# A change to a kernel

A Trainium2 kernel in Tile for eight cores. Each change is traced through the code before it is run; then its result is given, and at the end why.

## The inputs

From the reference program:

~~~python
D_MODEL = 1024
BATCH = 1
SEQ = 1024
DEPTH = 1
CHUNK = 64
D_MIX = D_MODEL
D_POOL = D_MIX // 2
POOL_WINDOWS = (2, 4, 8, 16)
N_POOL_GROUPS = len(POOL_WINDOWS)
POOL_GROUP = D_POOL // N_POOL_GROUPS
D_SGU = D_MIX - D_POOL
SGU_HEADS = 4
SGU_HEAD_DIM = D_SGU // SGU_HEADS
SGU_BLOCK = 128
D_IN = D_POOL + 2 * D_SGU
PEER_HEADS = 8
N_KEYS = 128
N_EXPERTS = N_KEYS * N_KEYS
PEER_TOPK = 16
D_QUERY = 256
D_HALF = D_QUERY // 2
PEER_TOKEN_BLOCK = 128
EPS = 1e-6
kernel_name = "hybrid_pool_sgu_peer_block"
_drawn_inputs = setup_float32
def setup_float32(seed: int = 0) -> dict:
    key = jax.random.key(0)
    ks = jax.random.split(key, 16)
    f32 = jnp.float32
    L, D = DEPTH, D_MODEL
    x = jax.random.normal(ks[0], (BATCH, SEQ, D), f32)
    norm1_g = 1.0 + 0.02 * jax.random.normal(ks[1], (L, D), f32)
    w_in = jax.random.normal(ks[2], (L, D, D_IN), f32) * D ** -0.5
    pool_w = jax.random.normal(ks[3], (L, N_POOL_GROUPS, POOL_GROUP, POOL_GROUP), f32) * POOL_GROUP ** -0.5
    pool_scale = 1.0 + 0.02 * jax.random.normal(ks[4], (L, D_POOL), f32)
    sgu_norm_g = 1.0 + 0.02 * jax.random.normal(ks[5], (L, D_SGU), f32)
    sgu_w = jax.random.normal(ks[6], (L, SGU_HEADS, SGU_BLOCK, SGU_BLOCK), f32) * SGU_BLOCK ** -0.5
    sgu_b = 1.0 + 0.02 * jax.random.normal(ks[7], (L, SGU_HEADS, SGU_BLOCK), f32)
    w_out = jax.random.normal(ks[8], (L, D_MIX, D), f32) * D_MIX ** -0.5
    norm2_g = 1.0 + 0.02 * jax.random.normal(ks[9], (L, D), f32)
    peer_wq = jax.random.normal(ks[10], (L, D, PEER_HEADS * D_QUERY), f32) * D ** -0.5
    peer_keys = jax.random.normal(ks[11], (L, 2, PEER_HEADS, N_KEYS, D_HALF), f32) * D_HALF ** -0.5
    peer_u = jax.random.normal(ks[12], (L, N_EXPERTS, D), f32) * D ** -0.5
    peer_v = jax.random.normal(ks[13], (L, N_EXPERTS, D), f32) * PEER_HEADS ** -0.5
    final_g = 1.0 + 0.02 * jax.random.normal(ks[14], (D,), f32)
    return {"x": x, "norm1_g": norm1_g, "w_in": w_in, "pool_w": pool_w,
            "pool_scale": pool_scale, "sgu_norm_g": sgu_norm_g, "sgu_w": sgu_w,
            "sgu_b": sgu_b, "w_out": w_out, "norm2_g": norm2_g, "peer_wq": peer_wq,
            "peer_keys": peer_keys, "peer_u": peer_u, "peer_v": peer_v,
            "final_g": final_g}
def setup_float32(seed=0):
    import zlib
    import numpy as np
    out = dict(_drawn_inputs(seed))
    spreads = {}
    factors = {'pool_scale': 11.663,
     'sgu_norm_g': 17.765,
     'sgu_b': 16.108,
     'norm2_g': 9.971,
     'final_g': 8.182}
    for name, (base, spread) in spreads.items():
        noise = np.random.default_rng([zlib.crc32(name.encode()), seed]).standard_normal(out[name].shape)
        drawn = base * np.exp(spread * noise) if base else spread * noise
        out[name] = __import__('jax').numpy.asarray(drawn.astype(out[name].dtype))
    for name, factor in factors.items():
        out[name] = (out[name] * factor).astype(out[name].dtype)
    return out
def setup_inputs():
    return {k: jnp.asarray(v).astype(jnp.bfloat16) for k, v in setup_float32(0).items()}
~~~

## The kernel

This version passes the check below. Parts that the changes do not touch are left out, as marked.

~~~python
# ... lines 1 to 3 stand in the diff
import concourse.tile as tile
from concourse import mybir
P = 128
ALL = [list(range(8))]
AF = mybir.ActivationFunctionType
OP = mybir.AluOpType
AX = mybir.AxisListType
F32 = mybir.dt.float32
BF = mybir.dt.bfloat16
I32 = mybir.dt.int32
NEG = -3.0e38
WINDOWS = (2, 4, 8, 16)
def input_shard_spec():
    c = ("core_a", "core_b", "hbm")
    return {"peer_wq": (None, None, c), "peer_keys": (None, None, c, None, None)}
def _bands():
    main = np.zeros((8, P, 4, P), np.float32)
    halo = np.zeros((8, 16, 4, P), np.float32)
    for c in range(8):
        for g, w in enumerate(WINDOWS):
            for t in range(P):
                pos = c * P + t
                n = min(pos + 1, w)
                for s in range(t - n + 1, t + 1):
                    if s >= 0:
                        main[c, s, g, t] += 1.0 / n
                    else:
                        halo[c, 16 + s, g, t] += 1.0 / n
                main[c, t, g, t] -= 1.0
    b = ml_dtypes.bfloat16
    return main.reshape(8, P, 512).astype(b), halo.reshape(8, 16, 512).astype(b)
def kernel(tc: tile.TileContext, ins: dict, outs: list) -> None:
    nc = tc.nc
    out = outs[0]
    b16 = ml_dtypes.bfloat16
    x = ins["x"][0]
    w_in, w_out, wq = ins["w_in"][0], ins["w_out"][0], ins["peer_wq"][0]
    u_tab, v_tab = ins["peer_u"][0], ins["peer_v"][0]
    band_np, halo_np = _bands()
    band_d = nc.inline_tensor(band_np, name="band_c")
    bhalo_d = nc.inline_tensor(halo_np, name="bhalo_c")
    ident_d = nc.inline_tensor(np.eye(P, dtype=np.float32).astype(b16), name="ident_c")
    iota_i_d = nc.inline_tensor(np.tile(np.arange(P, dtype=np.int32), (P, 1)), name="iotai_c")
    TB, GT = 16, 32
    NS = 32
    ND = P - NS
    iota_e_d = nc.inline_tensor(
        np.tile(np.repeat(np.arange(P, dtype=np.float32), TB), (P, 1)).astype(b16), name="iotae_c")
# ... lines 52 to 55 left out
                sel_np[r * 16 + a, s, s * 16 + a] = 1.0
    sel_d = nc.inline_tensor(sel_np.reshape(P, 8 * P).astype(b16), name="sel_c")
    pid = nc.sync.partition_id()
    with (
        tc.sbuf_pool(name="mem", bufs=1) as mem,
        tc.psum_pool(name="ps", bufs=2) as pp,
    ):
        sizes = {F32: 4, I32: 4, BF: 2}
        cursor = {"E1": 152 * 1024, "L1": 168 * 1024, "G": 190 * 1024}
        limit = {"E1": 190 * 1024, "L1": 184 * 1024, "G": 212832}
        def at(off, shape, dt, name):
            return mem.tile(shape, dt, name=name, offset=off)
        def in_(region, shape, dt, name):
            n = int(np.prod(shape[1:])) * sizes[dt]
            off = cursor[region]
            cursor[region] = off + (n + 31) // 32 * 32
            assert cursor[region] <= limit[region], (region, name)
            return mem.tile(shape, dt, name=name, offset=off)
        x_own = in_("E1", [P, 1024], BF, "x_own")
        x_halo = in_("E1", [16, 1024], BF, "x_halo")
        ident = in_("G", [P, P], BF, "ident")
        nc.sync.dma_start(out=ident[:], in_=ident_d[:, :])
        nc.sync.dma_start(out=x_own[:], in_=x[bass.ds(pid * P, P), :])
        nc.sync.dma_start(out=x_halo[:], in_=x[bass.ds((pid * P + 1008) % 1024, 16), :])
        vecs = in_("G", [24, P], BF, "vecs")
        nc.scalar.dma_start(out=vecs[0:8, :], in_=ins["norm1_g"][0].rearrange("(a b) -> a b", b=P))
        nc.scalar.dma_start(out=vecs[8:16, :], in_=ins["norm2_g"][0].rearrange("(a b) -> a b", b=P))
        nc.scalar.dma_start(out=vecs[16:20, :], in_=ins["pool_scale"][0].rearrange("(a b) -> a b", b=P))
        nc.scalar.dma_start(out=vecs[20:24, :], in_=ins["sgu_norm_g"][0].rearrange("(a b) -> a b", b=P))
        w_in_s = at(114688, [P, 8, 1536], BF, "w_in_s")
        for k in range(8):
            nc.sync.dma_start(out=w_in_s[:, k, :], in_=w_in[k * P:(k + 1) * P, :])
        band = in_("E1", [P, 512], BF, "band")
        bhalo = in_("E1", [16, 512], BF, "bhalo")
        nc.sync.dma_start(out=band[:], in_=band_d[bass.ds(pid, 1), :, :].rearrange("a p f -> (a p) f"))
        nc.sync.dma_start(out=bhalo[:], in_=bhalo_d[bass.ds(pid, 1), :, :].rearrange("a p f -> (a p) f"))
        pool_w = in_("E1", [P, 4, P], BF, "pool_w")
        nc.sync.dma_start(out=pool_w[:], in_=ins["pool_w"][0].rearrange("g c d -> c g d"))
        sgu_w = in_("E1", [P, 4, P], BF, "sgu_w")
        nc.sync.dma_start(out=sgu_w[:], in_=ins["sgu_w"][0].rearrange("h i j -> i h j"))
        sgu_b = in_("E1", [P, 512], BF, "sgu_b")
        nc.sync.dma_start(
            out=sgu_b[:], in_=ins["sgu_b"][0].rearrange("h i -> (h i)").unsqueeze(0).to_broadcast([P, 512]))
        w_out_s = at(139264, [P, 8, 1024], BF, "w_out_s")
        w_out_v = w_out.rearrange("(k p) n -> p k n", p=P)
        for k in range(0, 8, 2):
# ... lines 102 to 108 stand in the diff
        for i in range(0, 8, 2):
            nc.sync.dma_start(out=u_h[0][:, i:i + 2, :], in_=u_v[:, i:i + 2, :])
        iota_i = in_("G", [P, P], I32, "iota_i")
        mhalf = in_("G", [P, 1], F32, "mhalf")
        nc.gpsimd.memset(mhalf[:], -0.5)
        def rstd_of(ss, n, rows, nm, lo=0):
            ms = in_("G", [P, 1], F32, nm + "_ms")
            nc.vector.tensor_scalar(ms[lo:lo + rows, :], ss, 1.0 / n, 1e-6, OP.mult, OP.add)
            r = in_("G", [P, 1], F32, nm + "_r")
            nc.gpsimd.tensor_tensor(r[lo:lo + rows, :], ms[lo:lo + rows, :], mhalf[lo:lo + rows, :], OP.pow)
            return r[lo:lo + rows, :]
        warm = in_("E1", [P, 512], BF, "warm")
        nc.vector.memset(warm[:], 0.0)
        wg = in_("E1", [P, 1], F32, "wg")
        nc.scalar.activation(wg[:], warm[:, 0:1], AF.Gelu_apprx_tanh)
        for n in range(18):
            pw = pp.tile([P, 512], F32, name="pw", tag="g")
            nc.tensor.matmul(pw[:], warm[:, 0:P], warm[:], start=True, stop=True)
        pt = pp.tile([P, 1024], BF, name="pt", tag="tr")
        nc.tensor.transpose(pt[:, 0:24], vecs[:], ident[0:24, 0:24])
        vcol = in_("G", [P, 24], F32, "vcol")
        nc.vector.tensor_copy(vcol[:], pt[:, 0:24])
        g1, g2, psc, gsg = vcol[:, 0:8], vcol[:, 8:16], vcol[:, 16:20], vcol[:, 20:24]
        junk = in_("E1", [P, 1024], BF, "junk")
        ss1 = in_("E1", [P, 2], F32, "ss1")
        nc.scalar.activation(junk[:], x_own[:], AF.Square, accum_out=ss1[:, 0:1])
        nc.scalar.activation(junk[0:16, :], x_halo[:], AF.Square, accum_out=ss1[0:16, 1:2])
        r1 = rstd_of(ss1[:, 0:1], 1024.0, P, "n1")
        r1h = rstd_of(ss1[0:16, 1:2], 1024.0, 16, "n1h")
        xn = in_("E1", [P, 1024], BF, "xn")
        xnh = in_("E1", [16, 1024], BF, "xnh")
        nc.vector.tensor_scalar(xn[:], x_own[:], r1, None, OP.mult)
        nc.vector.tensor_scalar(xnh[:], x_halo[:], r1h, None, OP.mult)
        xnT = in_("E1", [P, 8, 144], BF, "xnT")
        pt = pp.tile([P, 1024], BF, name="pt", tag="tr")
        for k in range(8):
            nc.tensor.transpose(pt[:, k * P:(k + 1) * P], xn[:, k * P:(k + 1) * P], ident[:])
        for k in (0, 4):
            nc.vector.tensor_tensor(
                xnT[:, k:k + 4, 0:P], pt[:, k * P:(k + 4) * P].rearrange("p (k t) -> p k t", t=P),
                g1[:, k:k + 4].unsqueeze(2).to_broadcast([P, 4, P]), OP.mult)
        pt = pp.tile([P, 1024], BF, name="pt", tag="tr")
        for k in range(8):
            nc.tensor.transpose(pt[:, k * 16:(k + 1) * 16], xnh[:, k * P:(k + 1) * P], ident[0:16, 0:16])
        nc.vector.tensor_tensor(
            xnT[:, :, P:144], pt[:, 0:128].rearrange("p (k t) -> p k t", t=16),
            g1.unsqueeze(2).to_broadcast([P, 8, 16]), OP.mult)
        for n in range(6):
            pw = pp.tile([P, 512], F32, name="pw", tag="g")
            nc.tensor.matmul(pw[:], warm[:, 0:P], warm[:], start=True, stop=True)
        pa = pp.tile([P, 512], F32, name="pa", tag="a")
        pv = pp.tile([P, 512], F32, name="pv", tag="b")
        pu = pp.tile([P, 512], F32, name="pu", tag="a")
        ph = pp.tile([P, 512], F32, name="ph", tag="b")
        for k in range(8):
            st, sto = k == 0, k == 7
            nc.tensor.matmul(pv[:], xnT[:, k, 0:P], w_in_s[:, k, 1024:1536], start=st, stop=sto)
            nc.tensor.matmul(pa[:], xnT[:, k, 0:P], w_in_s[:, k, 0:512], start=st, stop=sto)
            nc.tensor.matmul(ph[0:16, :], xnT[:, k, P:144], w_in_s[:, k, 0:512], start=st, stop=sto)
        for n in range(4):
# ... lines 169 to 175 stand in the diff
        a_s = in_("E1", [P, 512], BF, "a_s")
        ah_s = in_("E1", [16, 512], BF, "ah_s")
        nc.vector.tensor_copy(a_s[:], pa[:])
        nc.vector.tensor_copy(ah_s[:], ph[0:16, :])
        uT = in_("E1", [P, 512], F32, "uT")
        nc.scalar.activation(uT[:], pu[:], AF.Gelu_apprx_tanh)
        abT = in_("E1", [P, 8, P], BF, "abT")
        pd = pp.tile([P, 512], F32, name="pd", tag="a")
        for g in range(4):
            sl = slice(g * P, (g + 1) * P)
            nc.tensor.matmul(pd[:, sl], a_s[:, sl], band[:, sl], start=True, stop=False)
            nc.tensor.matmul(pd[:, sl], ah_s[:, sl], bhalo[:, sl], start=False, stop=True)
        dT = in_("E1", [P, 512], BF, "dT")
        nc.scalar.copy(dT[:], pd[:])
        py = pp.tile([P, 512], F32, name="py", tag="b")
        for g in range(4):
            sl = slice(g * P, (g + 1) * P)
            nc.tensor.matmul(py[:, sl], pool_w[:, g, :], dT[:, sl], start=True, stop=True)
        nc.vector.tensor_tensor(
            abT[:, 0:4, :], py[:].rearrange("p (g t) -> p g t", t=P),
            psc.unsqueeze(2).to_broadcast([P, 4, P]), OP.mult)
        st6 = in_("E1", [P, 6], F32, "st6")
        mv = in_("E1", [P, 2], F32, "mv")
        nc.vector.bn_stats(st6[:], vg[:])
        nc.vector.bn_aggr(mv[:], st6[:])
        rv = rstd_of(mv[:, 1:2], 1.0, P, "nv")
        vn = in_("E1", [P, 512], BF, "vn")
        nc.vector.tensor_scalar(vn[:], vg[:], mv[:, 0:1], rv, OP.subtract, OP.mult)
        wsT = in_("E1", [P, 4, P], BF, "wsT")
        pt = pp.tile([P, 1024], BF, name="pt", tag="tr")
        for h in range(4):
            nc.tensor.transpose(pt[:, h * P:(h + 1) * P], sgu_w[:, h, :], ident[:])
        nc.vector.tensor_copy(wsT[:].rearrange("p h i -> p (h i)"), pt[:, 0:512])
        nc.vector.memset(wsT[64:128, :, 0:64], 0.0)
        pg = pp.tile([P, 512], F32, name="pg", tag="a")
        for h in range(4):
            sl = slice(h * P, (h + 1) * P)
            nc.tensor.matmul(pg[:, sl], vn[:, sl], wsT[:, h, :], start=True, stop=True)
        gt = in_("E1", [P, 512], F32, "gt")
        for h in range(4):
            sl = slice(h * P, (h + 1) * P)
            nc.vector.scalar_tensor_tensor(gt[:, sl], pg[:, sl], gsg[:, h:h + 1], sgu_b[:, sl], OP.mult, OP.add)
        nc.vector.tensor_tensor(abT[:, 4:8, :].rearrange("p h t -> p (h t)"), gt[:], uT[:], OP.mult)
        h_s = in_("G", [P, 1024], F32, "h_s")
        ss2 = in_("E1", [P, 2], F32, "ss2")
        ph0 = pp.tile([P, 512], F32, name="ph0", tag="a")
        ph1 = pp.tile([P, 512], F32, name="ph1", tag="b")
        for phn, n in ((ph0, 0), (ph1, 1)):
            for k in range(4):
                nc.tensor.matmul(phn[:], abT[:, k, :], w_out_s[:, k, n * 512:(n + 1) * 512], start=k == 0, stop=False)
        for phn, n in ((ph0, 0), (ph1, 1)):
            for k in range(4, 8):
                nc.tensor.matmul(phn[:], abT[:, k, :], w_out_s[:, k, n * 512:(n + 1) * 512], start=False, stop=k == 7)
        for n, phn in enumerate((ph0, ph1)):
            sl = slice(n * 512, (n + 1) * 512)
            nc.vector.tensor_tensor(h_s[:, sl], phn[:], x_own[:, sl], OP.add)
            nc.scalar.activation(junk[:, sl], h_s[:, sl], AF.Square, accum_out=ss2[:, n:n + 1])
        ss2t = in_("E1", [P, 1], F32, "ss2t")
# ... lines 234 to 240 stand in the diff
            nc.vector.tensor_scalar(xb[:, sl], h_s[:, sl], r2, None, OP.mult)
            for k in range(4):
                nc.tensor.transpose(pts[n][:, k * P:(k + 1) * P], xb[:, (n * 4 + k) * P:(n * 4 + k + 1) * P], ident[:])
        nc.vector.tensor_tensor(
            xbT[:, 0:4, :], pts[0][:, 0:512].rearrange("p (k t) -> p k t", t=P),
            g2[:, 0:4].unsqueeze(2).to_broadcast([P, 4, P]), OP.mult)
        for k in range(4):
            nc.scalar.activation(xbT[:, 4 + k, :], pts[1][:, k * P:(k + 1) * P], AF.Copy, scale=g2[:, 4 + k:5 + k])
# ... lines 249 to 261 stand in the diff
        pt = pp.tile([P, 1024], BF, name="pt", tag="tr")
        for j in range(2):
            nc.tensor.transpose(pt[:, j * P:(j + 1) * P], keys[:, j, :], ident[:])
        nc.vector.tensor_copy(keysT[:].rearrange("p a b -> p (a b)"), pt[:, 0:256])
        uT_s = at(32 * 1024, [P, 8, 2048], BF, "uT_s")
        def u_transpose(i):
            pt = pp.tile([P, 1024], BF, name="pt", tag="tr")
            for k in range(8):
                nc.tensor.transpose(pt[:, k * P:(k + 1) * P], u_h[i // 8][:, i % 8, k * P:(k + 1) * P], ident[:])
            eng = nc.scalar.copy if i % 3 else nc.vector.tensor_copy
# ... lines 272 to 278 stand in the diff
                remote_sem=sems[0], repeat="R p f -> S p R f")
            cc.wait_inc(sems[0], inc, acquire=[xall[:]])
            def after_exchange(dst):
                nc.gpsimd.tensor_copy(dst, xall[0:1, 0:dst.shape[1], 0, 0:2])
            after_exchange(iota_i[0:1, 0:4].rearrange("p (a b) -> p a b", b=2).bitcast(BF)[:, :, 0:2])
            after_exchange(u_h[1][0:1, 0:8:2, 0:2])
            after_exchange(iota_e[0:1, 0:1, 0:2])
            after_exchange(v_s[0:1, 0:16:4, 0:2])
            after_exchange(sel[0:1, 0:1, 0:2])
            after_exchange(fg[0:1, 0:2].unsqueeze(1))
            nc.sync.dma_start(out=xs_d[:, :], in_=xs[ND:P, :])
            nc.sync.dma_start(out=iota_i[:], in_=iota_i_d[:, :])
            for i in range(0, 8, 2):
                nc.sync.dma_start(out=u_h[1][:, i:i + 2, :], in_=u_v[:, 8 + i:10 + i, :])
            nc.sync.dma_start(out=iota_e[:].rearrange("p a b -> p (a b)"), in_=iota_e_d[:, :])
            for i in range(0, 16, 4):
                nc.sync.dma_start(out=v_s[:, i:i + 4, :], in_=v_v[:, i:i + 4, :])
            nc.sync.dma_start(out=sel[:].rearrange("p a b -> p (a b)"), in_=sel_d[:, :])
            nc.sync.dma_start(out=fg[:], in_=ins["final_g"][:].unsqueeze(0).to_broadcast([P, 1024]))
            qT = at(152 * 1024, [P, 2, 1024], BF, "qT")
            for hf in range(2):
                for p in range(2):
                    pq = pp.tile([P, 512], F32, name="pq", tag="a" if p else "b")
                    for k in range(8):
                        nc.tensor.matmul(pq[:], wq_s[:, k, p * P:(p + 1) * P], xall[:, hf * 4:hf * 4 + 4, k, :],
                                         start=k == 0, stop=k == 7)
                    nc.scalar.copy(qT[:, p, hf * 512:(hf + 1) * 512], pq[:])
            sc = at(156 * 1024, [P, 16, P], F32, "sc")
            s2b = [in_("L1", [P, P], F32, f"s2_{n}") for n in range(2)]
            t16 = in_("L1", [P, 8, 2, 16], F32, "t16")
            for q4 in range(4):
                pq = pp.tile([P, 512], F32, name="pq", tag="a" if q4 % 2 else "b")
                for j in range(4):
                    hp = q4 * 4 + j
                    h, p = hp // 2, hp % 2
                    nc.tensor.matmul(pq[:, j * P:(j + 1) * P], qT[:, p, h * P:(h + 1) * P], keysT[:, p, :],
                                     start=True, stop=True)
                nc.vector.scalar_tensor_tensor(
                    sc[:, q4 * 4:(q4 + 1) * 4, :].bitcast(I32), pq[:].bitcast(I32).rearrange("p (a b) -> p a b", b=P),
                    -128, iota_i[:].unsqueeze(1).to_broadcast([P, 4, P]), OP.bitwise_and, OP.bitwise_or)
                for j in range(4):
                    hp = q4 * 4 + j
                    h, p = hp // 2, hp % 2
                    s2 = s2b[j % 2]
                    nc.vector.max(t16[:, h, p, 0:8], sc[:, hp, :])
                    nc.vector.match_replace(s2[:], t16[:, h, p, 0:8], sc[:, hp, :], NEG)
# ... lines 325 to 329 left out
            nc.vector.tensor_scalar(ii[:, :, 0, :], t16[:, :, 0, :].bitcast(I32), 127, 7,
                                    OP.bitwise_and, OP.logical_shift_left)
            nc.vector.tensor_scalar(ii[:, :, 1, :], t16[:, :, 1, :].bitcast(I32), 127, None, OP.bitwise_and)
            mx = in_("L1", [P, 8], F32, "mx")
            nc.vector.scalar_tensor_tensor(mx[:], t16[:, :, 0, 0], 1.0, t16[:, :, 1, 0], OP.add, OP.add)
            t1m = in_("L1", [P, 8, 16], F32, "t1m")
            nc.vector.tensor_tensor(t1m[:], t16[:, :, 0, :], mx[:].unsqueeze(2).to_broadcast([P, 8, 16]), OP.subtract)
            cv = at(164 * 1024, [P, 8, 54], F32, "cv")
            ci = at(164 * 1024 + 1792, [P, 8, 54], I32, "ci")
            off = 0
            for lo, hi, nb in ((0, 1, 16), (1, 2, 8), (2, 4, 5), (4, 8, 3), (8, 16, 1)):
                na = hi - lo
                for dst, s1, s2, op in ((cv, t1m[:, :, lo:hi], t16[:, :, 1, 0:nb], OP.add),
                                    (ci, ii[:, :, 0, lo:hi], ii[:, :, 1, 0:nb], OP.bitwise_or)):
                    nc.vector.tensor_tensor(
                        dst[:, :, off:off + na * nb].rearrange("p h (a b) -> p h a b", b=nb),
                        s1.unsqueeze(3).to_broadcast([P, 8, na, nb]),
                        s2.unsqueeze(2).to_broadcast([P, 8, na, nb]), op)
                off += na * nb
            key = in_("L1", [P, 8, 54], F32, "key")
            nc.vector.scalar_tensor_tensor(key[:].bitcast(I32), cv[:].bitcast(I32), -16384, ci[:],
                                           OP.bitwise_and, OP.bitwise_or)
            best = in_("L1", [P, 8, 16], F32, "best")
            for h in range(8):
                k2 = k2b[h % 2]
                nc.vector.max(best[:, h, 0:8], key[:, h, :])
                nc.vector.match_replace(k2[:], best[:, h, 0:8], key[:, h, :], NEG)
                nc.vector.max(best[:, h, 8:16], k2[:])
            eg = in_("L1", [P, 8, 16], F32, "eg")
            nc.scalar.activation(eg[:], best[:], AF.Exp, bias=1.0)
            zs = in_("L1", [P, 8], F32, "zs")
            nc.vector.tensor_reduce(zs[:], eg[:], AX.X, OP.add)
            nc.vector.reciprocal(zs[:], zs[:])
            lists = in_("L1", [P, 3, P], BF, "lists")
            nc.vector.tensor_tensor(lists[:, 2, :].rearrange("p (h k) -> p h k", k=16), eg[:],
                                    zs[:].unsqueeze(2).to_broadcast([P, 8, 16]), OP.mult)
            ij = in_("L1", [P, 2, P], I32, "ij")
            bb = best[:].rearrange("p h k -> p (h k)").bitcast(I32)
            nc.vector.tensor_scalar(ij[:, 0, :], bb, 7, 127, OP.logical_shift_right, OP.bitwise_and)
            nc.vector.tensor_scalar(ij[:, 1, :], bb, 127, None, OP.bitwise_and)
            nc.vector.tensor_copy(lists[:, 0:2, :], ij[:])
            pt = pp.tile([P, 1024], BF, name="pt", tag="tr")
            for j in range(3):
                nc.tensor.transpose(pt[:, j * P:(j + 1) * P], lists[:, j, :], ident[:])
            lTs = in_("L1", [P, 3, P], BF, "lTs")
            nc.vector.tensor_copy(lTs[:].rearrange("p a b -> p (a b)"), pt[:, 0:384])
            inc = cc.remote_dma_broadcast_einops(
# ... lines 377 to 453 stand in the diff
                    f0, f1 = f0[:, 0:512], f0[:, 512:1024]
                else:
                    f0 = pp.tile([P, 512], F32, name="f0", tag="g")
                    f1 = pp.tile([P, 512], F32, name="f1", tag="g")
                for e in range(2 if q < 3 else 0):
# ... lines 459 to 502 stand in the diff
~~~

## The check

Each version is built for the chip and then run in the instruction-level simulator with its race detector on. The run must end, and the outputs must be finite and agree with the reference within bounds. A version can fail by a data race, a semaphore race, a deadlock, NaN or inf, wrong values, a read of memory that it has not written, or a refusal by the build. The simulator fills memory that was never written with NaN and refuses most reads of bytes that still belong to an earlier tile. Tile gives a tile its slot at its first write; tiles of one tag take their slots in the order in which the code first writes them, while other ready work may be reordered; a deadlock over slots is found when the kernel is built. The race detector takes semaphore waits and drains, with what follows from them, as order. Queue order serves between TensorE's matmuls and transposes, except in the row-tile case below; on another engine it does not order a compute instruction's write after an earlier compute instruction's read, whatever the distance. It also counts as data races, when nothing orders them, two engines on one PSUM bank and 32-partition quadrant, reads included; two matmuls from different row tiles of one tiling mode into one bank and quadrant; and two Pool instructions in which different Q7 cores both read or both write the same 16 partitions, the cores being counted from each operand's start partition. A wait on an engine's compute instruction covers its earlier compute instructions. Most reads of SBUF or PSUM bytes last written under another tensor's name are refused, padding included.

## Change 1, to the kernel above

~~~diff
--- before.py
+++ after.py
@@ -1,3 +1,4 @@
+from contextlib import ExitStack
 import numpy as np
 import ml_dtypes
 import concourse.bass as bass
@@ -102,7 +103,7 @@
             nc.sync.dma_start(out=w_out_s[:, k:k + 2, :], in_=w_out_v[:, k:k + 2, :])
         xs = in_("E1", [P, 1024], BF, "xs")
         nc.sync.dma_start(out=xs[ND:P, :], in_=ins["norm2_g"][0].unsqueeze(0).to_broadcast([NS, 1024]))
-        keys = in_("G", [P, 2, P], BF, "keys")
+        keys = at(106 * 1024, [P, 2, P], BF, "keys")
         nc.sync.dma_start(out=keys[:], in_=ins["peer_keys"][0, :, 0].rearrange("p k d -> k p d"))
         u_v = u_tab.rearrange("(c i p) d -> c p i d", c=8, p=P)[bass.ds(pid, 1)].rearrange("c p i d -> (c p) i d")
         u_h = [at(16384 * n, [P, 8, 1024], BF, f"u_s{n}") for n in range(2)]
@@ -169,7 +170,7 @@
             for k in range(8):
                 nc.tensor.matmul(pu[:, n * P:(n + 1) * P], w_in_s[:, k, 512 + n * P:512 + (n + 1) * P],
                                  xnT[:, k, 0:P], start=k == 0, stop=k == 7)
-        wq_s = at(128 * 1024, [P, 8, 256], BF, "wq_s")
+        wq_s = at(96 * 1024, [P, 8, 256], BF, "wq_s")
         nc.sync.dma_start(out=wq_s[:], in_=wq.rearrange("(k p) n -> p k n", p=P))
         vg = in_("E1", [P, 512], F32, "vg")
         nc.scalar.activation(vg[:], pv[:], AF.Gelu_apprx_tanh)
@@ -234,7 +235,7 @@
         nc.vector.tensor_tensor(ss2t[:], ss2[:, 0:1], ss2[:, 1:2], OP.add)
         r2 = rstd_of(ss2t[:], 1024.0, P, "n2")
         xb = in_("E1", [P, 1024], BF, "xb")
-        xbT = in_("G", [P, 8, P], BF, "xbT")
+        xbT = at(104 * 1024, [P, 8, P], BF, "xbT")
         pts = [pp.tile([P, 1024], BF, name="pt", tag="tr") for _ in range(2)]
         for n in range(2):
             sl = slice(n * 512, (n + 1) * 512)
@@ -249,13 +250,13 @@
         xs_d = tc.dram_tile([NS, 1024], BF, name="xs_d")
         nc.vector.tensor_tensor(xs[ND:P, :], xb[ND:P, :], xs[ND:P, :], OP.mult)
         xall = at(65536, [P, 8, 8, P], BF, "xall")
-        Gsb = [at((128 + 8 * c) * 1024, [P, 8, 16, GT], BF, f"Gs{c}") for c in range(2)]
-        Gr = [at((112 + 8 * c) * 1024, [P, 8, 16, GT], BF, f"Gr{c}") for c in range(2)]
+        Gsb = [at((96 + 8 * c) * 1024, [P, 8, 16, GT], BF, f"Gs{c}") for c in range(2)]
+        Gr = [at((80 + 8 * c) * 1024, [P, 8, 16, GT], BF, f"Gr{c}") for c in range(2)]
         fin = in_("L1", [P, 1024], BF, "fin")
         lT = in_("G", [P, 3, P], BF, "lT")
         sel = in_("G", [P, 8, P], BF, "sel")
         fg = in_("G", [P, 1024], BF, "fg")
-        v_s = at(81920, [P, 16, 1024], BF, "v_s")
+        v_s = at(112 * 1024, [P, 16, 1024], BF, "v_s")
         v_v = v_tab.rearrange("(c i p) d -> c p i d", c=8, p=P)[bass.ds(pid, 1)].rearrange("c p i d -> (c p) i d")
         iota_e = in_("L1", [P, P, TB], BF, "iota_e")
         keysT = in_("G", [P, 2, P], BF, "keysT")
@@ -272,7 +273,7 @@
             eng(uT_s[:, :, i * P:(i + 1) * P], pt[:].rearrange("p (k e) -> p k e", e=P))
         for i in range(8):
             u_transpose(i)
-        with tc.collective(replica_groups=ALL, shared_outs=[xall[:], lT[:]], sems=2) as cc:
+        with tc.collective(replica_groups=ALL, shared_outs=[xall[:], lT[:], Gr[0][:], Gr[1][:]], sems=4) as cc:
             sems = list(cc.sems)
             inc = cc.remote_dma_broadcast_einops(
                 xall[:].rearrange("p r k t -> p r (k t)"), xbT[:].rearrange("p k t -> p (k t)"),
@@ -377,77 +378,169 @@
                 lT[:].rearrange("p a t -> p (a t)"), lTs[:].rearrange("p a t -> p (a t)"),
                 remote_sem=sems[1], rearrange="R (S k) f -> S (R k) f")
             cc.wait_inc(sems[1], inc, acquire=[lT[:]])
-        with tc.collective(replica_groups=ALL, shared_outs=[Gr[0][:], Gr[1][:]], sems=2) as cc:
-            sems = list(cc.sems)
-            def gates(c):
-                G = Gsb[c % 2] if c < 2 else at((128 + 8 * (c % 2)) * 1024, [P, 8, 16, GT], BF, f"Gs{c}")
-                for o in range(0, GT, TB):
-                    A = at(152 * 1024, [P, P, TB], BF, f"A{c}_{o}")
-                    B = at(156 * 1024, [P, P, TB], BF, f"B{c}_{o}")
-                    def bc(j):
-                        return lT[:, j, c * GT + o:c * GT + o + TB].unsqueeze(1).to_broadcast([P, P, TB])
-                    nc.vector.tensor_tensor(A[:], iota_e[:], bc(0), OP.is_equal)
-                    nc.vector.tensor_tensor(A[:], A[:], bc(2), OP.mult)
-                    nc.vector.tensor_tensor(B[:], iota_e[:], bc(1), OP.is_equal)
-                    for t4 in range(0, TB, 4):
-                        pgm = pp.tile([P, 4, P], F32, name="pgm", tag="g")
-                        for t in range(4):
-                            nc.tensor.matmul(pgm[:, t, :], B[:, :, t4 + t], A[:, :, t4 + t], start=True, stop=True)
-                        nc.scalar.copy(
-                            G[:].rearrange("p s i t -> p (s i) t")[:, :, o + t4:o + t4 + 4],
-                            pgm[:].rearrange("p t f -> p f t"))
-                return G
-            def send_gates(cc, sem, c, G):
+            act_h = [at(16384 * n, [P, 8, 8, ND], BF, f"act{n}") for n in range(2)]
+            def u_block(b):
+                i, hf = b // 2, b % 2
+                pz = pp.tile([P, 512], F32, name="pz", tag="a" if hf else "b")
+                for k in range(8):
+                    nc.tensor.matmul(pz[:, 0:4 * ND], uT_s[:, k, i * P:(i + 1) * P],
+                                     xall[:, hf * 4:hf * 4 + 4, k, 0:ND], start=k == 0, stop=k == 7)
+                nc.scalar.activation(act_h[i // 8][:, i % 8, hf * 4:hf * 4 + 4, :],
+                                     pz[:, 0:4 * ND].rearrange("p (r t) -> p r t", t=ND), AF.Gelu_apprx_tanh)
+            for b in range(16):
+                u_block(b)
+            stack = ExitStack()
+            stack.enter_context(tc.manual_schedule())
+            AB, Gs = {}, {}
+            def gate_hots(g):
+                base = 144 if g in (1, 3) else 152
+                A = at(base * 1024, [P, P, TB], BF, f"A{g}")
+                B = at((base + 4) * 1024, [P, P, TB], BF, f"B{g}")
+                def bc(j):
+                    return lT[:, j, g * TB:(g + 1) * TB].unsqueeze(1).to_broadcast([P, P, TB])
+                nc.vector.tensor_tensor(A[:], iota_e[:], bc(0), OP.is_equal)
+                nc.vector.tensor_tensor(A[:], A[:], bc(2), OP.mult)
+                nc.vector.tensor_tensor(B[:], iota_e[:], bc(1), OP.is_equal)
+                AB[g] = (A, B)
+            def gate_sums(g):
+                A, B = AB[g]
+                c, o = g // 2, g % 2 * TB
+                if o == 0:
+                    Gs[c] = Gsb[c] if c < 2 else at(96 * 1024, [P, 8, 16, GT], BF, "Gs2")
+                for t4 in range(0, TB, 4):
+                    pgm = pp.tile([P, 4, P], F32, name="pgm", tag="g")
+                    for t in range(4):
+                        nc.tensor.matmul(pgm[:, t, :], B[:, :, t4 + t], A[:, :, t4 + t], start=True, stop=True)
+                    nc.scalar.copy(
+                        Gs[c][:].rearrange("p s i t -> p (s i) t")[:, :, o + t4:o + t4 + 4],
+                        pgm[:].rearrange("p t f -> p f t"))
+            def send_gates(cc, sem, c):
                 inc = cc.remote_dma_broadcast_einops(
-                    Gr[c][:].rearrange("p r i t -> p r (i t)"), G[:].rearrange("p s i t -> p s (i t)"),
+                    Gr[c][:].rearrange("p r i t -> p r (i t)"), Gs[c][:].rearrange("p s i t -> p s (i t)"),
                     remote_sem=sem, rearrange="R p S f -> S p R f")
                 cc.wait_inc(sem, inc, acquire=[Gr[c][:]])
-            send_gates(cc, sems[0], 0, gates(0))
             idx = in_("G", [P, NS], I32, "idx")
-            nc.vector.scalar_tensor_tensor(idx[:], lT[:, 0, ND:P], 128.0, lT[:, 1, ND:P], OP.mult, OP.add)
             dots = in_("G", [P, NS], F32, "dots")
+            act_s = in_("G", [P, NS], F32, "act_s")
             coef = in_("G", [P, NS], BF, "coef")
             ysp = pp.tile([P, 8, 64], F32, name="ysp", tag="tr")
-            slots = [12 * 1024, 14 * 1024, 28 * 1024, 30 * 1024] + [(160 + 2 * n) * 1024 for n in range(4)]
-            for t in range(NS):
-                xr = at(slots[t % 2], [P, 1024], BF, f"xr{t}")
-                ug = at(slots[2 + t % 3], [P, 1024], BF, f"ug{t}")
-                vg_ = at(slots[5 + t % 3], [P, 1024], BF, f"vg{t}")
-                nc.sync.dma_start(out=xr[:], in_=xs_d[t:t + 1, :].to_broadcast([P, 1024]))
-                nc.gpsimd.indirect_dma_start(ug[:], None, u_tab, bass.IndirectOffsetOnAxis(idx[:, t:t + 1], 0))
-                nc.gpsimd.indirect_dma_start(vg_[:], None, v_tab, bass.IndirectOffsetOnAxis(idx[:, t:t + 1], 0))
-                nc.vector.scalar_tensor_tensor(ug[:], ug[:], 1.0, xr[:], OP.mult, OP.mult, accum_out=dots[:, t:t + 1])
-                nc.scalar.activation(dots[:, t:t + 1], dots[:, t:t + 1], AF.Gelu_apprx_tanh)
-                nc.vector.tensor_tensor(coef[:, t:t + 1], dots[:, t:t + 1], lT[:, 2, ND + t:ND + t + 1], OP.mult)
-                for k in range(8):
-                    nc.tensor.matmul(ysp[:, k, t:t + 1], vg_[:, k * P:(k + 1) * P], coef[:, t:t + 1],
-                                     start=True, stop=True)
-            send_gates(cc, sems[1], 1, gates(1))
-            act_h = [at(16384 * n, [P, 8, 8, ND], BF, f"act{n}") for n in range(2)]
-            for i in range(16):
-                for hf in range(2):
-                    pz = pp.tile([P, 512], F32, name="pz", tag="a" if hf else "b")
+            free = {"x": [160, 162], "u": [12, 14, 184, 186], "v": [28, 30, 164, 166, 188]}
+            XR, UG, VR = {}, {}, {}
+            def row(kind, t, held):
+                off = free[kind].pop(0)
+                held[t] = (at(off * 1024, [P, 1024], BF, f"{kind}r{t}"), off)
+                return held[t][0]
+            def by_shuffle(t):
+                return t >= 14 or t % 2 == 1
+            xq = in_("G", [P, 2, 1024], BF, "xq")
+            nc.gpsimd.memset(xq[:], 0.0)
+            xq_q = xq[:].rearrange("(q r) n d -> q r n d", r=32)
+            started = set()
+            def prefetch_row(t):
+                if t < NS and by_shuffle(t) and t not in started:
+                    started.add(t)
+                    nc.sync.dma_start(out=xq_q[:, 0, len(started) % 2, :],
+                                      in_=xs_d[t:t + 1, :].to_broadcast([4, 1024]))
+                    SQ[t] = len(started) % 2
+            SQ = {}
+            def fetch():
+                while len(XR) < NS and free["x"]:
+                    t = len(XR)
+                    xr = row("x", t, XR)
+                    if not by_shuffle(t):
+                        nc.sync.dma_start(out=xr[:], in_=xs_d[t:t + 1, :].to_broadcast([P, 1024]))
+                while True:
+                    t = min(len(UG), len(VR))
+                    if t >= NS:
+                        break
+                    if len(UG) <= len(VR) and free["u"]:
+                        t = len(UG)
+                        nc.gpsimd.indirect_dma_start(row("u", t, UG)[:], None, u_tab,
+                                                     bass.IndirectOffsetOnAxis(idx[:, t:t + 1], 0))
+                    elif len(VR) < len(UG) and free["v"]:
+                        t = len(VR)
+                        nc.gpsimd.indirect_dma_start(row("v", t, VR)[:], None, v_tab,
+                                                     bass.IndirectOffsetOnAxis(idx[:, t:t + 1], 0))
+                    else:
+                        break
+            gone = set()
+            def release(kind, held, t):
+                if held[t][1] not in gone:
+                    free[kind].append(held[t][1])
+            def tick(t):
+                if t < NS:
+                    (xr, _), (ug, _) = XR[t], UG[t]
+                    if by_shuffle(t):
+                        nc.vector.stream_shuffle(xr[:].bitcast(F32), xq[:, SQ[t], :].bitcast(F32), [0] * 32)
+                        later = [n for n in range(t, NS) if by_shuffle(n) and n not in started]
+                        prefetch_row(later[0] if later else NS)
+                    if t < 14 and t % 2 == 0:
+                        nc.vector.scalar_tensor_tensor(ug[:], ug[:], 1.0, xr[:], OP.mult, OP.mult,
+                                                       accum_out=dots[:, t:t + 1])
+                    else:
+                        nc.vector.tensor_tensor(ug[:], ug[:], xr[:], OP.mult)
+                        nc.scalar.activation(ug[:], ug[:], AF.Copy, accum_out=dots[:, t:t + 1])
+                    release("x", XR, t)
+                    release("u", UG, t)
+                if 0 <= t - 1 < NS:
+                    e = slice(t - 1, t)
+                    nc.scalar.activation(act_s[:, e], dots[:, e], AF.Gelu_apprx_tanh)
+                    nc.vector.tensor_tensor(coef[:, e], act_s[:, e], lT[:, 2, ND + t - 1:ND + t], OP.mult)
+                if 0 <= t - 2 < NS:
+                    vr = VR[t - 2][0]
                     for k in range(8):
-                        nc.tensor.matmul(pz[:, 0:4 * ND], uT_s[:, k, i * P:(i + 1) * P], xall[:, hf * 4:hf * 4 + 4, k, 0:ND],
-                                         start=k == 0, stop=k == 7)
-                    nc.scalar.activation(act_h[i // 8][:, i % 8, hf * 4:hf * 4 + 4, :],
-                                         pz[:, 0:4 * ND].rearrange("p (r t) -> p r t", t=ND), AF.Gelu_apprx_tanh)
-            late = gates(2)
-        Gr += [at((32 + 8 * c) * 1024, [P, 8, 16, GT], BF, f"Gr{c + 2}") for c in range(1)]
+                        nc.tensor.matmul(ysp[:, k, t - 2:t - 1], vr[:, k * P:(k + 1) * P], coef[:, t - 2:t - 1],
+                                         start=True, stop=True)
+                    release("v", VR, t - 2)
+                fetch()
+            nc.vector.scalar_tensor_tensor(idx[:], lT[:, 0, ND:P], 128.0, lT[:, 1, ND:P], OP.mult, OP.add)
+            prefetch_row(1)
+            prefetch_row(3)
+            fetch()
+            W = {}
+            def weigh(s, n):
+                if n == 0:
+                    W[s] = at((144 + 4 * (s % 2)) * 1024, [P, 16, 8, 16], BF, f"W{s}")
+                c, o = s * 16 // GT, s * 16 % GT
+                isl = slice(n * 8, (n + 1) * 8)
+                nc.vector.tensor_tensor(
+                    W[s][:, isl], act_h[n][:, :, :, s * 16:(s + 1) * 16],
+                    Gr[c][:, :, isl, o:o + 16].rearrange("p r i t -> p i r t"), OP.mult)
+            u_plan = {0: [lambda: gate_hots(0)], 1: [lambda: gate_hots(1)], 2: [lambda: gate_sums(0)],
+                      4: [lambda: gate_sums(1), lambda: send_gates(cc, sems[2], 0), lambda: gate_hots(2)],
+                      6: [lambda: gate_sums(2), lambda: gate_hots(3)],
+                      8: [lambda: gate_sums(3), lambda: send_gates(cc, sems[3], 1)],
+                      14: [lambda: weigh(0, 0)]}
+            u_ticks = {3: 1, 4: 1, 5: 1, 6: 1, 7: 1, 8: 1, 9: 1, 10: 1, 11: 1, 12: 1, 13: 2, 14: 1, 15: 1}
+            nt = 0
+            for b in range(16):
+                for f in u_plan.get(b, []):
+                    f()
+                if b == 12:
+                    gone |= {184, 186, 188}
+                for _ in range(u_ticks.get(b, 0)):
+                    tick(nt)
+                    nt += 1
+                u_block(16 + b)
+            free["x"] += [40, 42]
+            free["u"] += [44]
+            free["v"] += [46, 60, 62]
+            weigh(0, 1)
+        Gr += [at(32 * 1024, [P, 8, 16, GT], BF, "Gr2")]
         Yr = [at((48 + 2 * s) * 1024, [P, 1024], BF, f"Yr{s}") for s in range(6)]
         fall = at(64 * 1024, [P, 8, 1024], BF, "fall")
         with tc.collective(
                 replica_groups=ALL, sems=11,
                 shared_outs=[fall[:], Gr[2][:]] + [y[:] for y in Yr]) as cc:
             sems = list(cc.sems)
-            send_gates(cc, sems[0], 2, late)
+            fetch()
             def finish_quarter(q):
                 lo = q * 32
                 rows = slice(lo, lo + 32)
                 if q == 3:
                     yT = at(160 * 1024, [P, 8, P], BF, "yT")
-                    nc.gpsimd.memset(yT[:], 0.0)
-                    nc.scalar.copy(yT[:, :, ND:P], ysp[:, :, 0:NS])
+                    nc.vector.memset(yT[:], 0.0)
+                    nc.vector.tensor_copy(yT[:, :, ND:P], ysp[:, :, 0:NS])
                     f0 = pp.tile([P, 1024], BF, name="pt", tag="tr")
                     for k in range(8):
                         nc.tensor.transpose(f0[:, k * P:(k + 1) * P], yT[:, k, :], ident[:])
@@ -459,44 +552,69 @@
                     for n, fn in enumerate((f0, f1)):
                         nc.tensor.matmul(fn[:], sel[:, 2 * q + e, :], Yr[2 * q + e][:, n * 512:(n + 1) * 512],
                                          start=e == 0, stop=e == 1)
+                yield
                 fs = in_("G", [P, 2], F32, f"fs{q}")
-                fj = at((184) * 1024, [P, 1024], BF, f"fj{q}")
+                fj = at(184 * 1024, [P, 1024], BF, f"fj{q}")
                 for n, fn in enumerate((f0, f1)):
                     sl = slice(n * 512, (n + 1) * 512)
                     nc.vector.tensor_tensor(h_s[rows, sl], fn[rows, :], h_s[rows, sl], OP.add)
                     nc.scalar.activation(fj[rows, sl], h_s[rows, sl], AF.Square, accum_out=fs[rows, n:n + 1])
+                yield
                 ft = in_("G", [P, 1], F32, f"ft{q}")
                 nc.vector.tensor_tensor(ft[rows, :], fs[rows, 0:1], fs[rows, 1:2], OP.add)
                 r3 = rstd_of(ft[rows, :], 1024.0, 32, f"nf{q}", lo=lo)
+                yield
                 nc.vector.scalar_tensor_tensor(fin[rows, :], h_s[rows, :], r3, fg[rows, :], OP.mult, OP.mult)
                 inc = cc.remote_dma_broadcast_einops(
                     fall[rows, :, :], fin[rows, :], remote_sem=sems[7 + q], repeat="R p f -> S p R f")
                 cc.wait_inc(sems[7 + q], inc, acquire=[fall[rows, :, :]])
+                yield
                 nc.sync.dma_start(
                     out=out[0].rearrange("(r p) d -> p r d", r=8)[rows, :, :], in_=fall[rows, :, :])
-            for s in range(6):
-                W = at((144 + 4 * (s % 2)) * 1024, [P, 16, 8, 16], BF, f"W{s}")
-                Ys = at((186 + 2 * (s % 2)) * 1024, [P, 1024], BF, f"Ys{s}")
-                c, o = s * 16 // GT, s * 16 % GT
-                for n in range(2):
-                    isl = slice(n * 8, (n + 1) * 8)
-                    nc.vector.tensor_tensor(
-                        W[:, isl], act_h[n][:, :, :, s * 16:(s + 1) * 16],
-                        Gr[c][:, :, isl, o:o + 16].rearrange("p r i t -> p i r t"), OP.mult)
-                y0 = pp.tile([P, 512], F32, name="y0", tag="a")
-                y1 = pp.tile([P, 512], F32, name="y1", tag="b")
-                for i in range(16):
-                    nc.tensor.matmul(y0[:], W[:, i].rearrange("p r t -> p (r t)"), v_s[:, i, 0:512],
-                                     start=i == 0, stop=i == 15)
-                    nc.tensor.matmul(y1[:], W[:, i].rearrange("p r t -> p (r t)"), v_s[:, i, 512:1024],
-                                     start=i == 0, stop=i == 15)
-                nc.scalar.copy(Ys[:, 0:512], y0[:])
-                nc.vector.tensor_copy(Ys[:, 512:1024], y1[:])
-                inc = cc.remote_dma_broadcast_einops(
-                    Yr[s][:], Ys[:], remote_sem=sems[1 + s], rearrange="R (S a) d -> S (R a) d")
-                cc.wait_inc(sems[1 + s], inc, acquire=[Yr[s][:]])
-                if s in (2, 4):
-                    finish_quarter(s // 2 - 1)
-                if s == 5:
-                    finish_quarter(3)
-                    finish_quarter(2)
+            fin_at = {10: 0, 18: 1, 21: 3}
+            running = []
+            Y = {}
+            for vb in range(24):
+                s, qd = vb // 4, vb % 4
+                if vb in (1, 4):
+                    gate_hots(4 if vb == 1 else 5)
+                if vb in (3, 6):
+                    gate_sums(4 if vb == 3 else 5)
+                if vb == 6:
+                    send_gates(cc, sems[0], 2)
+                if qd == 1 and s < 5:
+                    weigh(s + 1, 0)
+                    weigh(s + 1, 1)
+                if nt < NS + 2:
+                    tick(nt)
+                    nt += 1
+                for gen in list(running):
+                    if next(gen, 0) == 0:
+                        running.remove(gen)
+                if vb in fin_at:
+                    gen = finish_quarter(fin_at[vb])
+                    next(gen)
+                    running.append(gen)
+                if qd == 0:
+                    Y[s] = (pp.tile([P, 512], F32, name="y0", tag="a"), pp.tile([P, 512], F32, name="y1", tag="b"))
+                y0, y1 = Y[s]
+                for i in range(qd * 4, qd * 4 + 4):
+                    for n, yn in enumerate((y0, y1)):
+                        nc.tensor.matmul(yn[:], W[s][:, i].rearrange("p r t -> p (r t)"),
+                                         v_s[:, i, n * 512:(n + 1) * 512], start=i == 0, stop=i == 15)
+                if qd == 3:
+                    Ys = at((186 + 2 * (s % 2)) * 1024, [P, 1024], BF, f"Ys{s}")
+                    nc.scalar.copy(Ys[:, 0:512], y0[:])
+                    (nc.vector.tensor_copy if s == 5 else nc.scalar.copy)(Ys[:, 512:1024], y1[:])
+                    inc = cc.remote_dma_broadcast_einops(
+                        Yr[s][:], Ys[:], remote_sem=sems[1 + s], rearrange="R (S a) d -> S (R a) d")
+                    cc.wait_inc(sems[1 + s], inc, acquire=[Yr[s][:]])
+            while nt < NS + 2:
+                tick(nt)
+                nt += 1
+            running.append(finish_quarter(2))
+            while running:
+                for gen in list(running):
+                    if next(gen, 0) == 0:
+                        running.remove(gen)
+            stack.close()
~~~

### Trace

1. Hunks in order.
 - `ExitStack` is imported.
 - `keys` moves from G to 106 KiB, `wq_s` from 128 to 96 KiB, `xbT` from G to 104 KiB.
 - `Gsb` moves to 96/104 KiB, `Gr` to 80/88 KiB, `v_s` to 112 KiB.
 - The first collective takes `Gr[0]`, `Gr[1]` and four semaphores; the second collective is gone.
 - `u_block(0..15)` runs early. From there a manual schedule interleaves gate work, 34 `tick`s and `u_block(16..31)`.
 - Gather rows come from free lists, and some x rows come by `stream_shuffle` from the new `xq`.
 - The last collective runs 24 `vb` steps with finish generators.

2. Map of the moved buffers, in KiB.
 - `w_in_s` is 112–136 and `w_out_s` 136–152 (139264+16384=155648). `v_s` is 112–144, first written by `after_exchange(v_s[...])`, which needs `xall`, hence `xbT`, hence both weight products.
 - `wq_s` 96–100, `xbT` 104–106 and `keys` 106–106.5 lie where nothing earlier is placed.
 - `Gs0` 96–104 follows the `qT` matmuls. `Gs1` 104–112 covers `xbT`, the source of a remote send. Could it be overwritten too early? `gate_sums(2)` reads `lT`-derived hots, traced after that send, and a send is an accessor of its source tile.
 - `Gr` 80–96 lies above `xall` (64–80), with no earlier tenant, so announcing it at the first collective's entry is safe.

3. G holds 212832−194560=18272 bytes. The printed tiles are: ident 256, vecs 256, iota_i 512, mhalf 32, four early rstd pairs 256, vcol 96, h_s 4096, lT 768, sel 2048, fg 2048, keysT 512, idx/dots/act_s/coef 448, xq 4096, finish tiles 512. The sum is 15936, leaving 2336. Lines 325 to 329 are left out, and any G tile there is unseen; `ii` and `k2b` come from them.

4. Gate hots. g0 uses 152–160, g1 uses 144–152. `gate_hots(2)` at b=4 follows `gate_sums(0)` at b=2; `gate_hots(3)` at b=6 follows `gate_sums(1)` at b=4. `gate_sums(3)` is at b=8, and `W[0]` at 144 is first written at b=14. `gate_hots(4)` at vb=1 uses 152, read out at vb=3; g5 is written at vb=4 and read at vb=6. `W[1]` at 148 is written at vb=1. Every new tenant comes after the old one's last reader in program order. `Gs[2]` at 96 follows the send of chunk 0 at b=4.

5. Row slots by hand.
 - Initial `fetch()`: x0=160, x1=162; u0..u3=12,14,184,186; v0..v3=28,30,164,166. UG=VR=4 with no u left, so it breaks.
 - tick 0 frees 160 and 12: x2=160, u4=12, v4=188. tick 1: x3=162, u5=14. tick 2 frees 184 and v0's 28: v5=28, u6=184.
 - tick 6 frees 188: v9=188, u10=184. tick 7: v10=28, u11=186. tick 9 (b=12): v12=164, u13=14.
 - `gone` takes effect there. tick 10 drops 184; tick 11 drops 186 and 188. tick 12: u14=12, v14=28. tick 13: u15=14, v15=30.
 - Then 40, 42, 44, 46, 60, 62 are added: x16=40, x17=42, u16=44, v16=46. tick 14 gives u17=12, v17=60.
 Each `tick(t)` finds its row present.

6. Do these slots hit other tiles? `act_h[0]` is 12288 bytes, so it ends at 12; `act_h[1]` ends at 28. Slots 12–16 and 28–32 are free of them. 40–48 and 60–64 lie between `Gr2` (32–40), `Yr` (48–60) and `fall` (64–80), and they are granted only after `u_block(31)`, the last reader of `uT_s`. `Ys0` at 186 is written at vb=3 and `fj0` at 184 at vb=11, long after tick 11. `yT` at 160 is written at vb=21.

7. Does `finish_quarter(3)` read `ysp` complete? `u_ticks` sums to 10+2+1+1=14; vb 0..19 give 20 more, so nt=34 and column 31 is written at vb=19. `fin_at` starts q=3 at vb=21. Closed.

8. `xq`: could a read meet unwritten bytes or the wrong row? `nc.gpsimd.memset(xq[:], 0.0)` fills all partitions. The DMA puts a row at partitions 0, 32, 64, 96, stepping in dim 0 only, which the Trainium skill's DMA page allows. Row 1 gets slot 1 and row 3 slot 0; tick 1 reads slot 1 and then loads row 5 (`len(started)`=3) into slot 1. The shuffled sequence 1,3,…,13,14,15,…,31 keeps alternating; at tick 31 `later` is empty. The `[0] * 32` mask copies each quadrant's first partition, and source and destination are both [128,512] F32. Writer, name and width agree.

9. Dot products. `tensor_tensor(ug, ug, xr)` rounds products to bf16, then Copy with `accum_out=dots` sums in fp32. The rounding is small. `act_s` is written before `coef` reads it.

10. PSUM. `ysp` holds one "tr" bank from tick 2; f0 of q=3 takes the other. Each `ysp` matmul is a single product with `start=True`; the PSUM page says this clears bits, not data, so old columns survive. y0/y1 accumulate in banks "a" and "b". "g" serves `pgm` until vb=6, then f0/f1 from vb=10. No tag needs a third live tile.

11. Pool cores: the GPSIMD page warns that consecutive Pool instructions are no barrier. The `pow` of q=1 (vb=20) and of q=3 (vb=23) start at different partitions and share `mhalf`. `fin` of q=1 at vb=21 waits for its pow, and q=3's `ms` follows it on the Vector queue; q=3's pow waits for that `ms`. q=2's pow likewise follows `fin` of q=3. Ordered.

12. Waits. Chunks 0 and 1 use `sems[2]` and `sems[3]` of four; the last collective uses 0, 1–6 and 7–10 of eleven, each once. Could issue order hang? Every tick, send and slot reuse depends on earlier program text, and peers run the same text. `Yr` pairs are sent at vb 3/7, 11/15, 19/23, before quarters 0, 1 and 2 read them; chunk 2 is sent at vb=6, before `weigh(4, ...)` at vb=13. In the generator loop `next(gen, 0)` returns None until exhausted, so none is dropped early.

13. The manual schedule is entered inside one collective and closed inside another. The context managers do not nest; whether the builder minds cannot be read from the printed lines.

14. No fault was found. The riskiest new access is the reuse of slots 184/186/188 by `fj` and `Ys`, closed by `gone |= {184, 186, 188}` at b=12 together with ticks 10 and 11 at b=13. The remaining doubt is step 13 and the unseen lines. The forecast is a pass.

Verdict before the run: it passes the check (chance of passing: 77 in 100).

### Result

The version passed the check.

## Why change 1 passed

A near version read memory that it had not written, or went out of bounds:

~~~text
concourse.bass_interp.WorkerFailure: Worker process crashed during simulation: 1 (exit code 1), 2 (exit code 1), 3 (exit code 1), 4 (exit code 1), 5 (exit code 1), 6 (exit code 1), 7 (exit code 1), 8 (exit code 1)
Worker 1 raised RuntimeError: Attempt to read data for sbuf tensor xr1_971 (id: 95) accessed memory that's potentially conflicting with
- sc_576 (line 68, id: 70)
(The other workers' errors are in this exception's `raised`, and on stderr.)
~~~

From that version to this one (the hunks that bear on the fault; 2 others are left out):

~~~diff
--- before.py
+++ after.py
@@ -433,12 +433,20 @@
             def by_shuffle(t):
                 return t >= 14 or t % 2 == 1
+            xq = in_("G", [P, 2, 1024], BF, "xq")
+            nc.gpsimd.memset(xq[:], 0.0)
+            xq_q = xq[:].rearrange("(q r) n d -> q r n d", r=32)
+            started = set()
+            def prefetch_row(t):
+                if t < NS and by_shuffle(t) and t not in started:
+                    started.add(t)
+                    nc.sync.dma_start(out=xq_q[:, 0, len(started) % 2, :],
+                                      in_=xs_d[t:t + 1, :].to_broadcast([4, 1024]))
+                    SQ[t] = len(started) % 2
+            SQ = {}
             def fetch():
                 while len(XR) < NS and free["x"]:
                     t = len(XR)
                     xr = row("x", t, XR)
-                    if by_shuffle(t):
-                        nc.sync.dma_start(out=xr[:].rearrange("(q r) d -> q r d", r=32)[:, 0, :],
-                                          in_=xs_d[t:t + 1, :].to_broadcast([4, 1024]))
-                    else:
+                    if not by_shuffle(t):
                         nc.sync.dma_start(out=xr[:], in_=xs_d[t:t + 1, :].to_broadcast([P, 1024]))
                 while True:
@@ -464,5 +472,7 @@
                     (xr, _), (ug, _) = XR[t], UG[t]
                     if by_shuffle(t):
-                        nc.vector.stream_shuffle(xr[:].bitcast(F32), xr[:].bitcast(F32), [0] * 32)
+                        nc.vector.stream_shuffle(xr[:].bitcast(F32), xq[:, SQ[t], :].bitcast(F32), [0] * 32)
+                        later = [n for n in range(t, NS) if by_shuffle(n) and n not in started]
+                        prefetch_row(later[0] if later else NS)
                     if t < 14 and t % 2 == 0:
                         nc.vector.scalar_tensor_tensor(ug[:], ug[:], 1.0, xr[:], OP.mult, OP.mult,
@@ -485,4 +495,6 @@
                 fetch()
             nc.vector.scalar_tensor_tensor(idx[:], lT[:, 0, ND:P], 128.0, lT[:, 1, ND:P], OP.mult, OP.add)
+            prefetch_row(1)
+            prefetch_row(3)
             fetch()
             W = {}
~~~

The easiest place to break is the row that arrives on four partitions and is spread by `stream_shuffle`. The near version's message names `xr1` and `sc`: the read of `xr1` met bytes that still belonged to `sc`.

`xr1` takes x slot 162 KiB, inside `sc` (156 to 164 KiB: 16 × 128 × 4 bytes). There the DMA wrote only partitions 0, 32, 64 and 96 of `xr`, while the shuffle read `xr[:]` on all 128. The other 124 partitions still held `sc`.

In the passing version the shuffle reads `xq[:, SQ[t], :]`. `nc.gpsimd.memset(xq[:], 0.0)` has written every partition of both slots under that name, and the shuffle writes the whole of `xr` before the product reads it.

The rule is the check's, as the message shows: as for most reads, every byte that a `stream_shuffle`'s source operand covers must have been last written under that tensor's name, whichever partitions the mask `[0] * 32` selects.

The two slots carry the right rows: rows 1 and 3 go to slots 1 and 0, and each tick that shuffles then refills the slot it has just read, while a shuffled row is left to load.

On a chip. No chip run of this version is shown, and a pass in the simulator leaves that open.

The trace in hindsight. The forecast was right. Step 8 decided it: it asked whether `xq` could be read unwritten and closed that with the memset. 

Step 11 covers less than it seems: the q=1 and q=3 `pow` share the tile `mhalf` but touch rows 32–63 and 96–127, so that pair needed no order. The full-height `pow` of `n2` against a quarter's was the pair to test; it is ordered through `r2`, `xb` and the exchanges.

Step 3 rested partly on left-out lines, and step 13 left the builder's view of the crossed contexts open. The pass settles both: G fits, and the schedule opened in one collective may close in the next.

To carry over. When a DMA fills only some partitions of a reused slot and a shuffle then reads the full tile, check who wrote every partition of that operand under its own name. A buffer of its own, cleared once over all partitions, answers it here.
